# A change to a kernel

A Trainium2 kernel in raw Bass. Each change is traced through the code before it is run; then its result is given, and at the end why.

## The inputs

From the reference program:

~~~python
D_MODEL = 2048
BATCH = 1
SEQ = 256
DEPTH = 1
DEC_BATCH = 8
DEC_SEQ = 8
PAST_LEN = 2048
PAGE_SIZE = 128
N_HEADS_ATTN = 8
HEAD_DIM_QK = 64
HEAD_DIM_V = 2 * HEAD_DIM_QK
ATTN_WIDTH = N_HEADS_ATTN * HEAD_DIM_V
CONV_WIDTH = D_MODEL - ATTN_WIDTH
CONV_GROUPS = 8
CONV_KERNEL = 31
D_FF = 5632
D_PLE = 256
Q_BLOCK = 128
RMS_EPS = 1e-6
LN_EPS = 1e-5
NEG_INF = -1e30
QK_COLS = N_HEADS_ATTN * 2 * HEAD_DIM_QK
IN_COLS = 2 * QK_COLS + ATTN_WIDTH + 2 * CONV_WIDTH
POOL_NUM, POOL_DEN = 5, 4
kernel_name = "hymba_diffattn_conformer_step"
~~~

The reference program's inputs, by name, type and shape:

~~~text
x_prompt: float32 [1, 256, 2048]
x_sample: float32 [8, 8, 2048]
cache_k: float32 [1, 160, 128, 8, 128]
cache_v: float32 [1, 160, 128, 8, 128]
state_conv: float32 [1, 8, 30, 1024]
page_table: int32 [8, 16]
p_prompt: float32 [1, 1, 256, 256]
p_sample: float32 [1, 8, 8, 256]
g_ffn1: float32 [1, 2048]
w_ffn1_gate: float32 [1, 2048, 5632]
w_ffn1_up: float32 [1, 2048, 5632]
w_ffn1_down: float32 [1, 5632, 2048]
g_mix: float32 [1, 2048]
w_in: float32 [1, 2048, 5120]
lambda_q1: float32 [1, 64]
lambda_k1: float32 [1, 64]
lambda_q2: float32 [1, 64]
lambda_k2: float32 [1, 64]
g_subln: float32 [1, 128]
w_dw: float32 [1, 31, 1024]
b_dw: float32 [1, 1024]
g_conv_norm: float32 [1, 1024]
b_conv_norm: float32 [1, 1024]
w_out: float32 [1, 2048, 2048]
g_ffn2: float32 [1, 2048]
w_ffn2_gate: float32 [1, 2048, 5632]
w_ffn2_up: float32 [1, 2048, 5632]
w_ffn2_down: float32 [1, 5632, 2048]
g_ple: float32 [1, 2048]
w_ple_gate: float32 [1, 2048, 2048]
w_ple_proj: float32 [1, 256, 2048]
g_final: float32 [2048]
~~~

## The kernel

This version passes the check below. Parts that the changes do not touch are left out, as marked.

~~~python
from contextlib import ExitStack
import numpy as np
import concourse.bass as bass
from concourse import mybir
F32 = mybir.dt.float32
F32R = mybir.dt.float32r
I32 = mybir.dt.int32
ALU = mybir.AluOpType
ACT = mybir.ActivationFunctionType
AX = mybir.AxisListType
P = 128
D = 2048
SEQ = 256
NB = 8
TS = 8
NTOK = SEQ + NB * TS
KD = D // P
# ... lines 18 to 20 left out
HEADS = 8
# ... lines 22 to 26 left out
TAPS = 31
HIST = TAPS - 1
TAP_STEPS = TAPS + 1
# ... lines 30 to 38 left out
N_IN = 40
N_PRE = 8
N_WIN = N_IN - N_PRE
# ... lines 42 to 51 stand in the diff
RESTED = [sum(TAPS - n + 1 for n in POOL_TAPS[:c]) for c in range(9)]
S_FFN1 = 0
S_IN = S_FFN1 + N_FFN
# ... lines 55 to 61 left out
N_KEYS = NB * TS
KCOLS = PAST + NB * TS
EV0 = 4
G_FFN1, G_MIX, G_FFN2, G_PLE, G_FINAL = (KD * i for i in range(5))
G_CN = KD * 5
# ... lines 67 to 74 stand in the diff
V_AT = {8: (0,), 9: (1,), 10: (2,), 11: (3,), 12: (4, 5), 13: (6,), 14: (7,)}
# ... lines 76 to 83 stand in the diff
assert sorted(PROC) == list(range(N_WIN))
def splits_at(t):
    return slabs_at(t)[1:] + slabs_at(t + 1)[:1] if t >= 8 else slabs_at(t + 1)[:1]
def ring_order():
    order = [("S", 0)]
    for t in range(QUARTERS):
        it, q = divmod(t, GROUPS)
        b = it - LAG
        if it < NB:
            order += [("K", KV_SLOTS * it + 2 * q + e) for e in range(2)]
# ... lines 94 to 101 left out
def score_order():
    order = [(b, q) for b in range(2) for q in range(GROUPS)] + [(b, "new") for b in range(2)]
    return order + [(b, g) for b in range(2, NB) for g in (*range(GROUPS), "new")]
SCORE_AT = {what: n for n, what in enumerate(score_order())}
ORDER = ring_order()
RING_AT = {what: n for n, what in enumerate(ORDER)}
# ... lines 108 to 112 left out
def hymba_step(nc, x_t, slabs_ffn1, slabs_in, slabs_out, slabs_ffn2, slabs_ple, k_pool, v_pool, pages,
               state_ext, p_t, vecs, dw, lams, y_t, k_t, v_tok, conv_p, conv_s):
    ctx = ExitStack()
    with ctx:
# ... lines 117 to 122 left out
        def place(name, shape, dt=F32, offset=None):
            size = int(np.prod(shape[1:])) * 4
            size = (size + 31) // 32 * 32
            if offset is None:
# ... lines 127 to 151 left out
        sig = [place(f"sig{i}", [P, NTOK]) for i in range(2)]
        tmp = [place(f"tmp{i}", [P, NTOK]) for i in range(2)]
        gated = place("gated", [P, NTOK])
        ssq = place("ssq", [P, NTOK])
        rms = ssq
        rinv = place("rinv", [P, NTOK])
        ident = place("ident", [P, P])
        ones = place("ones", [P, P])
        vec = place("vec", [P, N_VEC])
        wdw = place("wdw", [P, 8, TAPS + 1])
        eps = place("eps", [P, 2])
# ... lines 163 to 187 left out
        y_c = place("y_c", [P, NTOK])
# ... lines 189 to 194 left out
        S = [place(f"S{i}", [P, KCOLS], offset=h_at + 4 * KCOLS * i) for i in range(2)]
# ... lines 196 to 198 left out
        wh_hi = [place(f"wh_hi{i}", [P, 8, P], F32R, offset=o) for i, o in enumerate(wh_at)]
        wh_lo = [place(f"wh_lo{i}", [P, 8, P], F32R, offset=o + 4 * 8 * P) for i, o in enumerate(wh_at)]
        def region(offset, end):
            cur = [offset]
            def put(name, shape, dt=F32):
                t = place(name, shape, dt, offset=cur[0])
                cur[0] += (int(np.prod(shape[1:])) * 4 + 31) // 32 * 32
                assert cur[0] <= end, name
# ... lines 207 to 212 left out
        Qb = [in_mid(f"Qb{i}", [P, HEADS, 32]) for i in range(QBUF)]
# ... lines 214 to 227 left out
        s_norm = [in_tab(f"s_norm{i}", [P, HEADS, n]) for i, n in enumerate((NTOK - SEQ - TS, TS))]
# ... lines 229 to 233 left out
        p_lo = place("p_lo", [P, PLE_K, NTOK], F32R, offset=p_at + 8 * PLE_K * NTOK)
        bank = [ctx.enter_context(nc.psum_tensor(f"bank{i}", [P, 512], F32)) for i in range(8)]
        NORM = bank[7]
# ... lines 237 to 242 stand in the diff
        vec_in = sem("vec_in")
        small_in = sem("small_in")
        state_in = sem("state_in")
# ... lines 246 to 290 left out
        conv_read = sem("conv_read")
        new_weighed = sem("new_weighed")
        v_turned = sem("v_turned")
        vtok_done = sem("vtok_done")
# ... lines 295 to 304 left out
        comb_mm = sem("comb_mm")
        o_done = sem("o_done")
# ... lines 307 to 321 left out
        mean_mm = sem("mean_mm")
        var_mm = sem("var_mm")
        ln_d = sem("ln_d")
        ln_sq = sem("ln_sq")
        ln_log = sem("ln_log")
# ... lines 327 to 341 left out
        xo_lo = sem("xo_lo")
# ... lines 343 to 349 left out
        X_FFN1, X_IN, X_FFN2, X_PLE = (KD * i for i in range(4))
        X_OF = {0: X_FFN1, 1: X_IN, 2: X_FFN2, 3: X_PLE}
        GAINS = {0: G_FFN1, 1: G_MIX, 2: G_FFN2, 3: G_PLE}
# ... lines 353 to 360 stand in the diff
        def window(b, head):
            flat = Qb[b % QBUF][:, :, :].rearrange("p h n -> p (h n)")
            at = 64 * (head // 2) + 16 * (head % 2)
# ... lines 364 to 366 left out
        def _(sp):
# ... lines 368 to 391 left out
            def two_pages(pool, pages_, slot):
                for e, page in enumerate(pages_):
# ... lines 394 to 409 left out
            for n, (kind, at) in enumerate(ORDER):
# ... lines 411 to 434 left out
            for j in range(RAW):
                sp.wait_ge(w_lo_done, S_OUT + OUT_SLOT.index(j) + 1)
# ... lines 437 to 456 left out
        def _(pool):
# ... lines 458 to 463 left out
            nc.gpsimd.memset(eps[:, 1:2], LN_EPS).then_inc(consts, 1)
# ... lines 465 to 467 left out
            def sum_squares(norm, last=True):
                def add(n, u):
                    pool.wait_ge(sq_done, KD * norm + n + 1)
                    pool.wait_ge(ssq_done, KD * norm + n)
                    nc.gpsimd.tensor_tensor(ssq[:, :], ssq[:, :], tmp[u][:, :], ALU.add).then_inc(ssq_done, 1)
                pool.wait_ge(sq_done, KD * norm + 1)
                nc.gpsimd.tensor_copy(ssq[:, :], tmp[0][:, :]).then_inc(ssq_done, 1)
# ... lines 475 to 487 left out
            def queries(b, taps=0):
                if b >= QBUF:
                    pool.wait_ge(new_scored, b - QBUF + 1)
                if taps:
                    pool.wait_ge(s_tapped, TAPPED[taps])
# ... lines 493 to 530 left out
            pool.wait_ge(k_read, HEADS)
            pool.dma_start(k_t, kT[:, :, :]).then_inc(stored, 16)
            def sample_taps(c):
# ... lines 534 to 543 left out
                nc.gpsimd.tensor_tensor(ys, tap_s[0][:, :, :], spread(TAPS), ALU.add).then_inc(s_tapped, 1)
# ... lines 545 to 552 left out
            for c in range(8):
# ... lines 554 to 556 left out
                if c == 2:
                    pool.wait_ge(vtok_done, HEADS)
                    pool.dma_start(v_tok[0:SEQ, :].rearrange("(a p) n -> p a n", p=P), vtok[:, 0:2, :]
                                   ).then_inc(stored, 16)
                    pool.dma_start(v_tok[SEQ:NTOK, :], vtok[P - NB * TS:P, 2, :]).then_inc(stored, 16)
            pool.wait_ge(ln_done, 8)
            pool.wait_ge(v_used, KV_SLOTS * NB)
# ... lines 564 to 570 stand in the diff
            sum_squares(4, last=False)
        @block.scalar
        def _(act):
# ... lines 574 to 584 left out
            def square(norm, n, buf):
# ... lines 586 to 588 left out
                nc.scalar.activation(tmp[buf][:, :], h[:, bass.ds(n, 1), :].rearrange("p o n -> p (o n)"),
                                     ACT.Square).then_inc(sq_done, 1)
            def root(norm):
                act.wait_ge(norm_mm, norm + 1)
                nc.scalar.activation(rms[:, :], NORM[:, 0:NTOK], ACT.Sqrt, bias=eps[:, 0:1],
# ... lines 594 to 601 left out
            def ffn_chunk(base, i, f_base, lag=None, norm_in=None, norm=None):
                s0 = base + FFN_SLABS * i
                def sigmoid(j):
                    if j < 8 and j % 2 == 0:
                        f = j // 2
                        act.wait_ge(gated_done, f_base + FPC * i + f + 1)
                        nc.scalar.activation(sig[f % 2][:, :], gated[:, :], ACT.Sigmoid).then_inc(sig_done, 1)
                for j in range(FFN_SLABS):
                    if not (norm_in == 0 and j == lag + 2):
                        split_next(base, 3 * i, j)
                    if j >= 9 and norm is not None:
# ... lines 613 to 616 left out
                    if norm_in is None or j > lag + 1:
# ... lines 618 to 624 left out
                    if j >= 8 and norm is not None:
# ... lines 626 to 652 left out
            def exp_tables():
                nc.scalar.preload_act_table_set("natural_log_exp_and_others")
            def sigmoid_tables():
                nc.scalar.preload_act_table_set("sigmoid_and_others")
# ... lines 657 to 667 left out
            def v_copy(j):
                act.wait_ge(v_turned, j + 1)
                nc.scalar.copy(vtok[:, :, P * j:P * j + P],
                               E_BANK[:, 0:3 * P].rearrange("p (a n) -> p a n", n=P)
                               ).then_inc(vtok_done, 1)
            def exp_scores(b, groups):
# ... lines 674 to 676 left out
                for g in groups:
                    cols = slice(512 * g, 512 * g + 512) if g < 4 else slice(PAST, KCOLS)
                    nc.scalar.activation(S[b % 2][:, cols], S[b % 2][:, cols], ACT.Exp,
                                         bias=e_bias[b % 2][:, g:g + 1],
                                         accum_out=l_part[b % 2][:, g:g + 1]).then_inc(exped, 1)
            def copy_ET(b, g):
                act.wait_ge(turned, PARTS * b + TURN_AT[g] + 1)
                if g == "new":
                    if b >= 2:
                        act.wait_ge(new_weighed, b - 1)
                    nc.scalar.copy(ET_new[b % 2][P - N_KEYS:P, :], T_BANK[P - N_KEYS:P, 0:P]).then_inc(et_done, 1)
                else:
                    if GROUPS * b + g >= 2:
# ... lines 690 to 700 left out
            def head_exps(hd):
                act.wait_ge(h_maxed, 2 * hd + 2)
                for m in range(2):
                    nc.scalar.activation(S_p[:, m, 0:P], S_p[:, m, 0:P], ACT.Exp,
                                         bias=head_max[:, 0, m:m + 1], accum_out=head_sum[:, 0, m:m + 1])
                for m in range(2):
                    e = nc.scalar.activation(S_p[:, m, P:3 * P], S_p[:, m, P:3 * P], ACT.Exp,
                                             bias=head_max[:, 1, m:m + 1], accum_out=head_sum[:, 1, m:m + 1])
# ... lines 709 to 720 left out
            def head_root(hd):
                act.wait_ge(sub_mm, hd + 1)
                nc.scalar.activation(head_sq[:, :], G_BANK[:, 0:SEQ], ACT.Ln, bias=eps[:, 0:1],
# ... lines 724 to 726 left out
            def conv_square(c):
                act.wait_ge(ln_d, c + 1)
                nc.scalar.activation(sig[1][:, :], tmp[1][:, :], ACT.Square).then_inc(ln_sq, 1)
            def conv_root(c):
# ... lines 731 to 737 stand in the diff
            def conv_sigmoid(c):
                act.wait_ge(ln_z, c + 1)
                nc.scalar.activation(sig[1][:, :], tmp[1][:, :], ACT.Sigmoid, bias=vec[:, B_CN + c:B_CN + c + 1]
                                     ).then_inc(ln_sig, 1)
            def glu_sigmoid(c):
                act.wait_ge(conv_read, 2 * c + 2)
                if c:
                    act.wait_ge(u_done, c)
                nc.scalar.activation(sig[0][:, :], gated[:, :], ACT.Sigmoid).then_inc(glu_sig, 1)
            def sample_square(part):
                act.wait_ge(o_done, (NB - 1, NB)[part])
                c0, c1 = S_PARTS[part]
                nc.scalar.activation(s_norm[part][:, :, :], oT[:, :, c0:c1], ACT.Square).then_inc(s_sqd, 1)
            def sample_root(part, out):
                act.wait_ge(s_mm, part + 1)
                n = HEADS * (S_PARTS[part][1] - S_PARTS[part][0])
                flat = s_norm[part][:, :, :].rearrange("p h n -> p (h n)")
                nc.scalar.activation(flat, out[:, 0:n], ACT.Ln, bias=eps[:, 0:1], scale=1.0 / P).then_inc(s_log, 1)
                act.wait_ge(s_log, part + 1)
                nc.scalar.activation(flat, flat, ACT.Exp, scale=-0.5).then_inc(s_r, 1)
            def conv_upper(c0, c1, name):
                act.wait_ge(half_mm, 2 * N_WIN)
                act.wait_ge(ln_done, c1)
                nc.scalar.copy(x_hi[:, HEADS + c0:HEADS + c1, 0:SEQ], u_p[:, c0:c1, 0:SEQ])
                nc.scalar.copy(x_hi[:, HEADS + c0:HEADS + c1, SEQ:NTOK].rearrange("p k (s t) -> p k s t", t=TS),
                               u_s[:, c0:c1, :, 0:TS]).then_inc(xo_hi, 1)
# ... lines 764 to 767 left out
            def sample_upper(part, name):
                c0, c1 = S_PARTS[part]
                act.wait_ge(s_done, part + 1)
                nc.scalar.copy(x_hi[:, 0:HEADS, c0:c1], oT[:, :, c0:c1]).then_inc(xo_hi, 1)
# ... lines 772 to 778 left out
            exp_tables()
            half_up(0)
            half_up(1)
            for t in range(FIRST_VALUES):
                for k in splits_at(t):
                    half_up(2 * PROC_AT[k])
                    half_up(2 * PROC_AT[k] + 1)
            exp_scores(0, (0, 1, 4, 2, 3))
# ... lines 787 to 793 stand in the diff
                if q == 0 and b >= 2:
                    out_read(b - 1)
                if first:
                    half_up(first[0])
                copy_ET(b, q)
                if t - 1 in V_AT:
                    v_copy(V_AT[t - 1][-1])
                if t == FIRST_VALUES + 7:
                    out_read(0)
                if turned_head is not None:
                    head_exps(turned_head)
# ... lines 805 to 812 stand in the diff
                    half_up(first[1])
                if q == 1:
# ... lines 815 to 853 stand in the diff
            sample_square(1)
            sample_root(1, H_BANK)
            sample_upper(1, "sample_b")
# ... lines 857 to 884 left out
            def gates(i, first, last):
                s0 = S_PLE + 2 + 4 * i
                def gate(j):
                    act.wait_ge(evacuated, E(s0 + j))
                    nc.scalar.activation(sig[j % 2][:, :], gated[:, :], ACT.Sigmoid).then_inc(sig_done, 1)
                for j in range(4):
# ... lines 891 to 896 left out
                    if first and j == 1:
                        root(3)
                        gate(0)
                    elif not (first and j == 0):
                        square(4, 4 * i + j - 1, (j - 1) % 2)
                    if first and j == 1:
                        square(4, 0, 0)
                    if not (first and j == 0):
                        gate(j)
# ... lines 906 to 911 left out
            exp_tables()
# ... lines 913 to 919 left out
            nc.scalar.activation(rinv[:, :], rms[:, :], ACT.Exp, scale=-0.5).then_inc(r_done, 1)
        @block.vector
        def _(dve):
# ... lines 923 to 945 left out
            def invert(norm):
                dve.wait_ge(rms_done, norm + 1)
                vt.reciprocal(rinv[:, :], rms[:, :]).then_inc(r_done, 1)
                dve.wait_ge(r_done, norm + 1)
            def ffn_chunk(base, i, f_base, lag=None, norm_in=None, norm=None):
                s0 = base + FFN_SLABS * i
                def evacuate(j):
# ... lines 953 to 962 left out
                    else:
# ... lines 964 to 966 left out
                        vt.tensor_tensor(gated[:, :], gated[:, :], sig[f % 2][:, :], ALU.mult).then_inc(silu_done, 1)
# ... lines 968 to 972 left out
                        vt.tensor_copy(mid_hi[:, f, :], tmp[f % 2][:, :]).then_inc(mid_hi_done, 1)
# ... lines 974 to 1067 left out
            def half_low(n):
                slot, _ = ring_full(("S", PROC[n // 2]))
                e = n % 2
                dve.wait_ge(wh_done, n + 1)
                vt.tensor_tensor(wh_lo[n % WBUF][:, :, :],
                                 ring[slot][:, 1024 * e:1024 * e + 1024].rearrange("p (k n) -> p k n", n=P),
                                 wh_hi[n % WBUF][:, :, :].bitcast(F32), ALU.subtract).then_inc(wl_done, 1)
# ... lines 1075 to 1081 left out
            def read_new(b):
                dve.wait_ge(new_scored, b + 1)
                if b >= 2:
                    dve.wait_ge(turned, PARTS * (b - 2) + TURN_AT["new"] + 1)
                vt.tensor_tensor_reduce(out=S[b % 2][:, PAST:KCOLS], in0=K_BANK[:, 0:N_KEYS],
                                        in1=new_tab[:, 56 - TS * b:56 - TS * b + N_KEYS], scale=1.0,
                                        scalar=-3.0e38, op0=ALU.add, op1=ALU.max,
                                        accum_out=g_max[b % 2][:, 4:5]).then_inc(s_read, 1)
            def maxima(b):
                dve.wait_ge(s_read, SCORE_AT[b, "new"] + 1)
                vt.tensor_tensor(g_top[:, :], g_max[b % 2][:, :], off_tab[:, :], ALU.add).then_inc(m_chain, 1)
                dve.wait_ge(m_chain, 2 * b + 1)
                vt.tensor_reduce(neg_max[:, :], g_top[:, :], AX.X, ALU.max, negate=True).then_inc(m_chain, 1)
                dve.wait_ge(m_chain, 2 * b + 2)
                if b >= 2:
                    dve.wait_ge(exped, PARTS * (b - 1))
                vt.tensor_scalar(e_bias[b % 2][:, :], off_tab[:, :], neg_max[:, :], None, ALU.add).then_inc(maxed, 1)
# ... lines 1099 to 1105 left out
            def out_store(b):
                dve.wait_ge(comb_mm, b + 1)
                at = N_KEYS * (b % 2)
                vt.tensor_copy(oT[:, :, SEQ + TS * b:SEQ + TS * b + TS].rearrange("p (j s) q -> p s j q", s=2),
                               E_BANK[:, at:at + N_KEYS].rearrange("p (s j q) -> p s j q", s=2, q=TS)
                               ).then_inc(o_done, 1)
            def read_k(j):
                dve.wait_ge(half_mm, 2 * PROC_AT[j] + 2)
                vt.tensor_tensor(kT[:, j, :], (G_BANK if j % 2 else D_BANK)[:, 0:NTOK], rinv[:, :], ALU.mult
                                 ).then_inc(k_read, 1)
            def read_v(j):
                dve.wait_ge(half_mm, 2 * PROC_AT[8 + j] + 2)
                if j:
                    dve.wait_ge(v_turned, j)
                vt.tensor_tensor(v_buf[:, :], E_BANK[:, 0:NTOK], rinv[:, :], ALU.mult).then_inc(v_read, 1)
            def read_value(c):
                dve.wait_ge(half_mm, 2 * PROC_AT[16 + 2 * c] + 2)
                vt.tensor_tensor(tmp[0][:, :], D_BANK[:, 0:NTOK], rinv[:, :], ALU.mult).then_inc(conv_read, 1)
            def read_gate(c):
                dve.wait_ge(half_mm, 2 * PROC_AT[17 + 2 * c] + 2)
                vt.tensor_tensor(gated[:, :], D_BANK[:, 0:NTOK], rinv[:, :], ALU.mult).then_inc(conv_read, 1)
            def glu(c):
                dve.wait_ge(glu_sig, c + 1)
                vt.tensor_tensor(u_p[:, c, HIST:HIST + SEQ], tmp[0][:, 0:SEQ], sig[0][:, 0:SEQ], ALU.mult)
                vt.tensor_tensor(u_s[:, c, :, HIST:HIST + TS],
                                 tmp[0][:, SEQ:NTOK].rearrange("p (s t) -> p s t", t=TS),
                                 sig[0][:, SEQ:NTOK].rearrange("p (s t) -> p s t", t=TS), ALU.mult
                                 ).then_inc(u_done, 1)
            def taps(c, first, end):
                y = (y_c[:, 0:SEQ], y_odd[:, :])
                if first == 0:
                    dve.wait_ge(u_done, c + 1)
                    if c:
                        dve.wait_ge(ln_d, c)
                def w(k):
                    return wdw[:, c, k:k + 1]
                def u(k):
                    return u_p[:, c, k:k + SEQ]
                for k in range(first, end):
                    if k == 0:
                        vt.tensor_scalar(y[0], u(0), w(0), w(TAPS), ALU.mult, ALU.add).then_inc(tapped, 1)
                    elif k == 1:
                        vt.tensor_scalar(y[1], u(1), w(1), None, ALU.mult).then_inc(tapped, 1)
                    else:
                        dve.wait_ge(tapped, TAP_STEPS * c + k - 1)
                        vt.scalar_tensor_tensor(out=y[k % 2], in0=u(k), scalar=w(k), in1=y[k % 2], op0=ALU.mult,
                                                op1=ALU.add).then_inc(tapped, 1)
                if end == TAPS:
                    dve.wait_ge(tapped, TAP_STEPS * c + TAPS)
                    vt.tensor_tensor(y[0], y[0], y[1], ALU.add).then_inc(tapped, 1)
            def conv_center(c):
# ... lines 1157 to 1163 stand in the diff
                vt.scalar_tensor_tensor(out=tmp[1][:, :], in0=tmp[1][:, :], scalar=vec[:, G_CN + c:G_CN + c + 1],
                                        in1=rms[:, :], op0=ALU.mult, op1=ALU.mult).then_inc(ln_z, 1)
            def conv_swish(c):
                beta = vec[:, B_CN + c:B_CN + c + 1]
                dve.wait_ge(ln_sig, c + 1)
                vt.scalar_tensor_tensor(out=u_p[:, c, 0:SEQ], in0=tmp[1][:, 0:SEQ], scalar=beta,
                                        in1=sig[1][:, 0:SEQ], op0=ALU.add, op1=ALU.mult)
                vt.scalar_tensor_tensor(out=u_s[:, c, :, 0:TS],
                                        in0=tmp[1][:, SEQ:NTOK].rearrange("p (s t) -> p s t", t=TS), scalar=beta,
                                        in1=sig[1][:, SEQ:NTOK].rearrange("p (s t) -> p s t", t=TS),
                                        op0=ALU.add, op1=ALU.mult).then_inc(ln_done, 1)
            def head_read(hd):
# ... lines 1176 to 1178 left out
                for m, src in enumerate((G_BANK, H_BANK)):
# ... lines 1180 to 1184 left out
            def head_weights(hd):
# ... lines 1186 to 1191 left out
                for i, cols in enumerate(blocks_):
# ... lines 1193 to 1195 left out
                for i, cols in enumerate(blocks_):
# ... lines 1197 to 1210 left out
            def conv_lower(c0, c1, name):
                dve.wait_ge(xo_hi, XO[name])
                k = slice(HEADS + c0, HEADS + c1)
                vt.tensor_tensor(x_lo[:, k, 0:SEQ], u_p[:, c0:c1, 0:SEQ], x_hi[:, k, 0:SEQ].bitcast(F32),
                                 ALU.subtract)
                vt.tensor_tensor(x_lo[:, k, SEQ:NTOK].rearrange("p k (s t) -> p k s t", t=TS),
                                 u_s[:, c0:c1, :, 0:TS],
                                 x_hi[:, k, SEQ:NTOK].bitcast(F32).rearrange("p k (s t) -> p k s t", t=TS),
                                 ALU.subtract).then_inc(xo_lo, 1)
            def sample_rest(c):
                for n, k in enumerate(range(POOL_TAPS[c], TAPS)):
                    rows = u_s[:, c, :, k:k + TS]
                    if n == 0:
                        vt.tensor_scalar(y_rest[:, :, :], rows, wdw[:, c, k:k + 1], None, ALU.mult
                                         ).then_inc(s_rest, 1)
                    else:
                        dve.wait_ge(s_rest, RESTED[c] + n)
                        vt.scalar_tensor_tensor(out=y_rest[:, :, :], in0=rows, scalar=wdw[:, c, k:k + 1],
                                                in1=y_rest[:, :, :], op0=ALU.mult, op1=ALU.add).then_inc(s_rest, 1)
            def sample_added(c):
                dve.wait_ge(s_tapped, TAPPED[c + 1])
                dve.wait_ge(s_rest, RESTED[c + 1] - 1)
                ys = y_c[:, SEQ:NTOK].rearrange("p (s t) -> p s t", t=TS)
                vt.tensor_tensor(ys, y_s[c % 2][:, :, :], y_rest[:, :, :], ALU.add).then_inc(s_rest, 1)
            def heads_lower(h0, h1, name):
                dve.wait_ge(xo_hi, XO[name])
                vt.tensor_tensor(x_lo[:, h0:h1, 0:SEQ], oT[:, h0:h1, 0:SEQ],
                                 x_hi[:, h0:h1, 0:SEQ].bitcast(F32), ALU.subtract).then_inc(xo_lo, 1)
            def sample_lower(part, name):
                c0, c1 = S_PARTS[part]
                dve.wait_ge(xo_hi, XO[name])
                vt.tensor_tensor(x_lo[:, 0:HEADS, c0:c1], oT[:, :, c0:c1], x_hi[:, 0:HEADS, c0:c1].bitcast(F32),
                                 ALU.subtract).then_inc(xo_lo, 1)
# ... lines 1244 to 1247 left out
            half_low(0)
            half_low(1)
            tables()
            dve.wait_ge(h_kept, 16)
            for t in range(FIRST_VALUES):
                it, q = divmod(t, GROUPS)
                if t < 7:
                    read_scores(it, q)
                for k in splits_at(t):
                    half_low(2 * PROC_AT[k])
                    half_low(2 * PROC_AT[k] + 1)
                read_k(t)
            read_scores(1, 3)
            for b in range(2):
                read_new(b)
                maxima(b)
            dve.wait_ge(state_in, 16)
            dve.wait_ge(small_in, 16 * N_SMALL)
            dve.wait_ge(consts, 2)
# ... lines 1267 to 1290 stand in the diff
                    read_scores(it, q)
                if q == 0 and b == 2:
# ... lines 1293 to 1346 stand in the diff
                    half_low(n)
                if q == 2:
                    inverse_sums(b)
# ... lines 1350 to 1366 stand in the diff
            sample_scale(1)
            sample_lower(1, "sample_b")
            slab_lower(1)
# ... lines 1370 to 1405 left out
            def gates(i, first, last):
                s0 = S_PLE + 2 + 4 * i
                def gate(j):
# ... lines 1409 to 1412 left out
                    vt.tensor_tensor(sig[j % 2][:, :], tile_of(proj, n), sig[j % 2][:, :], ALU.mult
                                     ).then_inc(silu_done, 1)
                    dve.wait_ge(silu_done, 88 + n + 1)
                    vt.tensor_tensor(tile_of(h, n), tile_of(h, n), sig[j % 2][:, :], ALU.add).then_inc(h_done, 1)
                for j in range(4):
# ... lines 1418 to 1420 left out
                    if first and j == 1:
                        invert(3)
                        gate(0)
                    if not (first and j == 0):
                        gate(j)
# ... lines 1426 to 1436 left out
        def _(pe):
            mm = nc.tensor.matmul
# ... lines 1439 to 1452 left out
            def sum_features(norm):
                pe.wait_ge(ssq_done, KD * norm + KD)
                mm(NORM[:, 0:NTOK], ones[:, :], ssq[:, :], start=True, stop=True).then_inc(norm_mm, 1)
            def ffn_chunk(base, i, f_base, norm, lag):
                s0 = base + FFN_SLABS * i
                first = isinstance(i, int)
                for j in range(8):
# ... lines 1460 to 1467 left out
                    dense(s0 + j, j, j, x_base=X_OF[norm] if first and j == 0 else None, x=X_BUF[norm],
                          half=1 if first and s0 + j == 0 else None)
                    if first and j == lag:
# ... lines 1471 to 1498 left out
            mm(H_BANK[:, 0:1], ones[0:1, :], lam_s[0:1, 5:6], start=True, stop=True).then_inc(lam_mm, 1)
            pe.wait_ge(evacuated, E(S_IN + 7))
            def pages_of(slot):
                return ring[slot][:, :].rearrange("p (g h k) -> p g h k", g=2, h=HEADS)
# ... lines 1503 to 1507 left out
            def half_of(n, out):
                hi, lo = wh_hi[n % WBUF], wh_lo[n % WBUF]
                pe.wait_ge(wl_done, n + 1)
                for i in range(8):
                    x = 8 * (n % 2) + i
                    mm(out, hi[:, i, :], x_hi[:, x, :], start=x == 0, stop=False)
                    mm(out, hi[:, i, :], x_lo[:, x, :], start=False, stop=False)
                    m = mm(out, lo[:, i, :], x_hi[:, x, :], start=False, stop=x == KD - 1)
                m.then_inc(half_mm, 1)
            def k_slab(j):
                if j >= 2:
                    pe.wait_ge(k_read, j - 1)
                for e in range(2):
                    half_of(2 * PROC_AT[j] + e, (G_BANK if j % 2 else D_BANK)[:, 0:NTOK])
            def v_half(j, e):
                if e == 0 and j:
                    pe.wait_ge(vtok_done, j)
                half_of(2 * PROC_AT[8 + j] + e, E_BANK[:, 0:NTOK])
            def conv_half(k, e):
                if e == 0:
                    c, gate = divmod(k - 2 * HEADS, 2)
                    if c == 0 and not gate:
# ... lines 1530 to 1537 stand in the diff
                    v_half(k - HEADS, e)
                else:
                    conv_half(k, e)
            def v_turn(j):
                pe.wait_ge(v_read, j + 1)
                for a, t0 in enumerate((0, P, NTOK - P)):
                    e = nc.tensor.transpose(E_BANK[:, P * a:P * a + P], v_buf[:, t0:t0 + P], ident[:, :])
                e.then_inc(v_turned, 1)
            def score(b, q):
# ... lines 1547 to 1550 left out
                for e2 in range(2):
                    keys = arrived(("K", KV_SLOTS * b + 2 * q + e2))
                    for odd_head in range(2):
                        for j in range(4):
                            head = 2 * j + odd_head
                            e = mm(K_BANK[32 * j:32 * j + 32, 256 * e2:256 * e2 + 256], window(b, head),
                                   keys[:, :, head, :], start=odd_head == 0, stop=odd_head == 1)
                    e.then_inc(k_used, 1)
            def score_new(b):
                pe.wait_ge(s_read, SCORE_AT[b, "new"])
                pe.wait_ge(k_read, HEADS)
                for odd_head in range(2):
                    for j in range(4):
                        head = 2 * j + odd_head
                        e = mm(K_BANK[32 * j:32 * j + 32, 0:N_KEYS], window(b, head), kT[:, head, SEQ:NTOK],
# ... lines 1566 to 1579 left out
            def weigh(b, g):
# ... lines 1581 to 1583 left out
                for e2 in range(2):
                    values = arrived(("V", KV_SLOTS * b + 2 * g + e2))
                    for i in range(2):
                        first = g == 0 and e2 == 0 and i == 0
                        last = g == 3 and e2 == 1 and i == 1
                        for j in range(4):
                            e = mm(O_BANK[b % 2][32 * j:32 * j + 32, 0:2 * P], ET[g % 2][:, 2 * e2 + i, 32 * j:32 * j + 32],
                                   values[:, i, 2 * j:2 * j + 2, :], start=first, stop=last, skip_group_check=True)
                    e.then_inc(v_used, 1)
            def weigh_new(b):
                pe.wait_ge(et_done, PARTS * b + TURN_AT["new"] + 1)
                pe.wait_ge(vtok_done, HEADS)
                for j in range(4):
                    e = mm(O_BANK[b % 2][32 * j:32 * j + 32, 0:2 * P], ET_new[b % 2][P - N_KEYS:P, 32 * j:32 * j + 32],
                           vtok[P - N_KEYS:P, 2, 2 * P * j:2 * P * j + 2 * P], start=False, stop=False,
                           skip_group_check=True)
                e.then_inc(new_weighed, 1)
            def combine(b):
                pe.wait_ge(o_read, b + 1)
                if b == 0:
                    pe.wait_ge(cchain, 20)
                if b >= 2:
                    pe.wait_ge(o_done, b - 1)
                for odd_head in range(2):
                    at = N_KEYS * (b % 2) + 32 * odd_head
                    e = mm(E_BANK[:, at:at + 32], O_n[:, odd_head, :],
                           comb[:, odd_head, :, :].rearrange("p j q -> p (j q)"), start=True, stop=True)
                e.then_inc(comb_mm, 1)
            def head_scores(hd):
                if hd == 0:
                    pe.wait_ge(k_read, HEADS)
# ... lines 1615 to 1618 left out
                for m, out in enumerate((G_BANK, H_BANK)):
                    rows = slice(QD * m, QD * m + QD)
                    for cols, keys_n, qs in ((0, P, 0), (P, 2 * P, P)):
                        e = mm(out[:, cols:cols + keys_n], qT[rows, hd, qs:qs + P], kT[rows, hd, 0:keys_n],
# ... lines 1623 to 1629 left out
            def head_values(hd):
                pe.wait_ge(h_wT, hd + 1)
                pe.wait_ge(vtok_done, hd + 1)
                v = [vtok[:, t, P * hd:P * hd + P] for t in range(2)]
                mm(H_BANK[:, 0:P], v[0], wT_p[:, 0:P], start=True, stop=True)
                mm(H_BANK[:, P:2 * P], v[0], wT_p[:, P:2 * P], start=True, stop=False)
                mm(H_BANK[:, P:2 * P], v[1], wT_p[:, 2 * P:3 * P], start=False, stop=True).then_inc(h_pv, 1)
            def head_sum(hd):
                pe.wait_ge(sub_sqd, hd + 1)
                mm(G_BANK[:, 0:SEQ], ones[:, :], head_sq[:, :], start=True, stop=True).then_inc(sub_mm, 1)
# ... lines 1640 to 1652 stand in the diff
                mm(out[:, 0:HEADS * (S_PARTS[part][1] - S_PARTS[part][0])], ones[:, :], sq, start=True, stop=True
                   ).then_inc(s_mm, 1)
            for t in range(FIRST_VALUES):
                if t == 7:
                    k_slab(t)
                score(*divmod(t, GROUPS))
                if t < 7:
                    k_slab(t)
            score_new(0)
            score_new(1)
# ... lines 1663 to 1669 stand in the diff
                    score(it, q)
                if q == 0 and b >= 2:
                    combine(b - 1)
                turn(b, q)
                if t - 1 in V_AT:
                    v_turn(V_AT[t - 1][-1])
                if ended_head is not None:
                    head_values(ended_head)
                if slabs:
# ... lines 1679 to 1686 stand in the diff
                    score_new(it)
                if t == FIRST_VALUES + 7:
# ... lines 1689 to 1691 left out
                if ended_head is not None and not slabs:
                    head_sum(ended_head)
                if begun_head is not None:
                    head_scores(begun_head)
                if turned_head is not None:
                    head_turn(turned_head)
                if q == 1:
                    turn(b, "new")
                if q == 2 and b >= 2:
# ... lines 1701 to 1708 stand in the diff
                    for e in range(2):
                        any_half(slabs[1], e)
            b = NB - 1
            combine(b - 1)
            turn(b, 0)
# ... lines 1714 to 1723 stand in the diff
            weigh(b, 2)
            weigh(b, 3)
            for j in range(4):
                pe.wait_ge(w_lo_done, S_OUT + j + 1)
                if j == 0:
                    pe.wait_ge(s_read, PARTS * NB)
                    pe.wait_ge(xo_lo, XO["conv_a"])
                elif j == 2:
                    pe.wait_ge(et_done, PARTS * NB)
                for n, k in enumerate(OUT_ORDER):
                    if j == 0:
                        if n == 2:
                            combine(NB - 1)
                        if k in FIRST_USE:
                            pe.wait_ge(xo_lo, XO[FIRST_USE[k]])
# ... lines 1739 to 1773 left out
            mm(NORM[:, 0:NTOK], ones[:, :], ssq[:, :], start=True, stop=False)
            pe.wait_ge(sq_done, KD * 4 + KD)
            mm(NORM[:, 0:NTOK], ones[:, :], tmp[1][:, :], start=False, stop=True).then_inc(norm_mm, 1)
# ... lines 1777 to 1791 left out
def kernel(**inp):
# ... lines 1793 to 1803 left out
    gate = as_slab(blocks(a["w_ple_gate"][0], KD, KD).transpose(1, 0, 2, 3))
# ... lines 1805 to 1845 left out
    return tuple(np.ascontiguousarray(o) for o in out)
~~~

## The check

Each version is built for the chip and then run in the instruction-level simulator with its race detector on. The run must end, and the outputs must be finite and agree with the reference within bounds. A version can fail by a data race, a semaphore race, a deadlock, NaN or inf, wrong values, a read of memory that it has not written, or a refusal by the build. The simulator fills memory that was never written with NaN and refuses most reads of bytes that still belong to an earlier tile.

## Change 1, to the kernel above

~~~diff
--- before.py
+++ after.py
@@ -42,10 +42,8 @@
 RING = 5
 WBUF = 3
 GROUPS = PAGES // 4
-PERIOD = 3
 LAG = 2
 FIRST_VALUES = GROUPS * LAG
-FIRST_CONV = FIRST_VALUES + 2
 QUARTERS = GROUPS * (NB + LAG)
 POOL_TAPS = (27,) * 7 + (16,)
 TAPPED = [sum(POOL_TAPS[:c]) for c in range(9)]
@@ -67,8 +65,19 @@
 B_CN = G_CN + 8
 G_SUB = B_CN + 8
 N_VEC = G_SUB + 1
-def conv_step(t):
-    return divmod(t - FIRST_CONV, PERIOD)
+CONV_AT = (10, 13, 16, 18, 21, 23, 26, 29)
+MEAN_AT = tuple(t + 5 for t in CONV_AT)
+TAPS_AT = tuple(tuple(range(max(CONV_AT[c] + 2, MEAN_AT[c - 1] if c else 0), MEAN_AT[c])) for c in range(8))
+def tile_at(times, t):
+    return times.index(t) if t in times else None
+def taps_at(t):
+    for c, quarters in enumerate(TAPS_AT):
+        if t in quarters:
+            n, i = len(quarters), quarters.index(t)
+            first, end = TAPS * i // n, TAPS * (i + 1) // n
+            cuts = [first + (end - first) * k // 5 for k in (0, 2, 3, 5)]
+            return c, list(zip(cuts, cuts[1:])), i == n - 1
+    return None
 HEAD_AT = (11, 13, 16, 18, 21, 23, 26, 28)
 def head_at(t):
     return HEAD_AT.index(t) if t in HEAD_AT else None
@@ -76,8 +85,8 @@
 def slabs_at(t):
     if t < 8:
         return (t,)
-    c, r = conv_step(t)
-    conv = (16 + 2 * c + r,) if 0 <= c < 8 and r < 2 else ()
+    value, gate = tile_at(CONV_AT, t), tile_at(CONV_AT, t - 1)
+    conv = (16 + 2 * value,) if value is not None else (17 + 2 * gate,) if gate is not None else ()
     return conv + tuple(8 + j for j in V_AT.get(t, ()))
 PROC = [k for t in range(QUARTERS) for k in slabs_at(t)]
 PROC_AT = {k: p for p, k in enumerate(PROC)}
@@ -237,6 +246,7 @@
         K_BANK, T_BANK, E_BANK = bank[0], bank[2], bank[3]
         O_BANK = (bank[4], bank[1])
         D_BANK, G_BANK, H_BANK = bank[5], bank[6], bank[7]
+        STATS = E_BANK[:, 2 * N_KEYS:2 * N_KEYS + NTOK]
         def sem(name):
             return ctx.enter_context(nc.semaphore(name))
         x_in = [sem(f"x_in{c}") for c in range(4)]
@@ -353,8 +363,8 @@
         X_BUF = {0: (x_hi, x_lo), 1: (x_hi, x_lo), 2: (x2_hi, x2_lo), 3: (x_hi, x_lo)}
         OUT_ORDER = list(range(HEADS, KD)) + list(range(HEADS))
         S_PARTS = ((SEQ, NTOK - TS), (NTOK - TS, NTOK))
-        XO = {"conv_a": 1, "heads_a": 2, "conv_b": 3, "conv_c": 4, "sample_a": 5, "sample_b": 6}
-        FIRST_USE = {HEADS + 4: "conv_b", KD - 1: "conv_c", 0: "sample_b"}
+        XO = {"conv_a": 1, "heads_a": 2, "conv_b": 3, "sample_a": 4, "sample_b": 5}
+        FIRST_USE = {HEADS + 4: "conv_b", 0: "sample_b"}
         def ring_full(what):
             n = RING_AT[what]
             return n % RING, 16 * (n // RING + 1)
@@ -564,7 +574,7 @@
             pool.dma_start(conv_p, u_p[:, :, SEQ:SEQ + HIST]).then_inc(conv_stored, 16)
             pool.dma_start(conv_s, u_s[:, :, :, :]).then_inc(conv_stored, 16)
             pool.wait_ge(conv_stored, 16 * 2)
-            pool.wait_ge(xo_lo, XO["conv_c"])
+            pool.wait_ge(xo_lo, XO["conv_b"])
             pool.dma_start(p_raw[:, :, :], p_t).then_inc(p_in, 16)
             for norm in (2, 3):
                 sum_squares(norm)
@@ -731,7 +741,7 @@
                 act.wait_ge(var_mm, c + 1)
                 if c:
                     act.wait_ge(ln_z, c)
-                nc.scalar.activation(rms[:, :], D_BANK[:, 0:NTOK], ACT.Ln, bias=eps[:, 1:2],
+                nc.scalar.activation(rms[:, :], STATS, ACT.Ln, bias=eps[:, 1:2],
                                      scale=1.0 / P).then_inc(ln_log, 1)
                 act.wait_ge(ln_log, c + 1)
                 nc.scalar.activation(rms[:, :], rms[:, :], ACT.Exp, scale=-0.5).then_inc(ln_r, 1)
@@ -787,7 +797,8 @@
             for t in range(FIRST_VALUES, QUARTERS - GROUPS):
                 it, q = divmod(t, GROUPS)
                 b = it - LAG
-                c, r = conv_step(t)
+                value, gate, glued = (tile_at(CONV_AT, t - n) for n in range(3))
+                meant, scaled_c, swished = (tile_at(MEAN_AT, t - n) for n in range(3))
                 begun_head, turned_head, ended_head = head_at(t), head_at(t - 1), head_at(t - 2)
                 first = [2 * PROC_AT[k] + e for k in splits_at(t)[:1] for e in range(2)]
                 second = [2 * PROC_AT[k] + e for k in splits_at(t)[1:] for e in range(2)]
@@ -805,8 +816,8 @@
                 if ended_head is not None:
                     head_out(ended_head)
                 exp_scores(it - 1, ((0,), (1, 4), (2,), (3,))[q])
-                if r == 2 and 0 <= c - 1 < 7:
-                    conv_square(c - 1)
+                if meant is not None:
+                    conv_square(meant)
                 if ended_head is not None:
                     head_root(ended_head)
                 if first:
@@ -815,39 +826,33 @@
                     copy_ET(b, "new")
                 if turned_head is not None:
                     head_copy(turned_head)
-                if r == 1:
+                if gate is not None or scaled_c is not None:
                     sigmoid_tables()
-                    if 0 <= c < 8:
-                        glu_sigmoid(c)
-                    if 0 <= c - 2 < 7:
-                        conv_sigmoid(c - 2)
+                    if scaled_c is not None:
+                        conv_sigmoid(scaled_c)
+                    if gate is not None:
+                        glu_sigmoid(gate)
                     exp_tables()
                 if len(V_AT.get(t, ())) == 2:
                     v_copy(V_AT[t][0])
-                if r == 2 and 0 <= c - 1 < 7:
-                    conv_root(c - 1)
+                if meant is not None:
+                    conv_root(meant)
                 for n in second:
                     half_up(n)
+                if t == 32:
+                    conv_upper(0, 4, "conv_a")
                 if t == 33:
-                    conv_upper(0, 4, "conv_a")
-                if t == 34:
                     heads_upper(0, HEADS, "heads_a")
             b = NB - 1
             out_read(b - 1)
             copy_ET(b, 0)
             copy_ET(b, 1)
-            conv_upper(4, 7, "conv_b")
             copy_ET(b, "new")
-            conv_square(7)
+            conv_upper(4, 8, "conv_b")
             copy_ET(b, 2)
-            conv_root(7)
-            sigmoid_tables()
-            conv_sigmoid(7)
-            exp_tables()
             sample_square(0)
             slab_upper(0)
             copy_ET(b, 3)
-            conv_upper(7, 8, "conv_c")
             sample_root(0, G_BANK)
             sample_upper(0, "sample_a")
             out_read(b)
@@ -1157,7 +1162,7 @@
                 dve.wait_ge(mean_mm, c + 1)
                 if c:
                     dve.wait_ge(ln_done, c)
-                vt.scalar_tensor_tensor(out=tmp[1][:, :], in0=D_BANK[:, 0:NTOK], scalar=-1.0 / P, in1=y_c[:, :],
+                vt.scalar_tensor_tensor(out=tmp[1][:, :], in0=STATS, scalar=-1.0 / P, in1=y_c[:, :],
                                         op0=ALU.mult, op1=ALU.add).then_inc(ln_d, 1)
             def conv_scale(c):
                 dve.wait_ge(ln_r, c + 1)
@@ -1267,24 +1272,26 @@
             for t in range(FIRST_VALUES, QUARTERS - GROUPS):
                 it, q = divmod(t, GROUPS)
                 b = it - LAG
-                c, r = conv_step(t)
+                value, gate, glued = (tile_at(CONV_AT, t - n) for n in range(3))
+                meant, scaled_c, swished = (tile_at(MEAN_AT, t - n) for n in range(3))
                 begun_head, turned_head, ended_head = head_at(t), head_at(t - 1), head_at(t - 2)
                 first = [2 * PROC_AT[k] + e for k in splits_at(t)[:1] for e in range(2)]
                 second = [2 * PROC_AT[k] + e for k in splits_at(t)[1:] for e in range(2)]
                 new_scores = q == GROUPS - 1 and it < NB
+                double = len(V_AT.get(t, ())) == 2
+                tapped_c, ranges, ends = taps_at(t) or (None, (), False)
+                if meant is not None:
+                    sample_added(meant)
                 if t - 1 in V_AT:
                     read_v(V_AT[t - 1][-1])
-                if r == 0 and 0 <= c - 2 < 7:
-                    conv_scale(c - 2)
+                if scaled_c is not None:
+                    conv_scale(scaled_c)
                 if head_at(t - 3) is not None:
                     head_scale(head_at(t - 3))
-                if r == 2:
-                    if 0 <= c - 1 < 7:
-                        sample_added(c - 1)
-                    if 0 <= c - 2 < 7:
-                        conv_swish(c - 2)
-                    if 0 <= c < 8:
-                        glu(c)
+                if swished is not None:
+                    conv_swish(swished)
+                if glued is not None:
+                    glu(glued)
                 if first:
                     half_low(first[0])
                 if it < NB:
@@ -1293,54 +1300,31 @@
                     out_store(0)
                 if q == 1 and b >= 2:
                     out_store(b - 1)
-                if r == 0 and 0 <= c - 1 < 8:
-                    taps(c - 1, 8, 13)
-                if r == 1 and 0 <= c - 1 < 8:
-                    taps(c - 1, 17, 21)
-                if r == 2 and 0 <= c - 1 < 7:
-                    conv_center(c - 1)
+                if meant is not None:
+                    conv_center(meant)
+                for n0, n1 in ranges[:1]:
+                    taps(tapped_c, n0, n1)
                 if turned_head is not None:
                     head_weights(turned_head)
                 if first:
                     half_low(first[1])
-                if r == 0:
-                    if 0 <= c - 1 < 8:
-                        taps(c - 1, 13, 15)
-                    if 0 <= c < 8:
-                        read_value(c)
-                    for n in second[:1]:
-                        half_low(n)
-                    if new_scores:
-                        read_new(it)
-                        maxima(it)
-                    if 0 <= c - 1 < 8:
-                        taps(c - 1, 15, 17)
-                if r == 1:
-                    if 0 <= c - 1 < 8:
-                        taps(c - 1, 21, 27)
-                    if 0 <= c < 8:
-                        read_gate(c)
-                    for n in second[:1]:
-                        half_low(n)
-                    if new_scores:
-                        read_new(it)
-                        maxima(it)
-                    if 0 <= c - 1 < 8:
-                        taps(c - 1, 27, TAPS)
-                        sample_rest(c - 1)
-                if r == 2:
-                    double = len(V_AT.get(t, ())) == 2
-                    if double:
-                        read_v(V_AT[t][0])
-                    if new_scores:
-                        read_new(it)
-                        maxima(it)
-                    if 0 <= c < 8 and not double:
-                        taps(c, 0, 4)
-                    for n in second[:1]:
-                        half_low(n)
-                    if 0 <= c < 8:
-                        taps(c, 0 if double else 4, 8)
+                for n0, n1 in ranges[1:2]:
+                    taps(tapped_c, n0, n1)
+                if value is not None:
+                    read_value(value)
+                if gate is not None:
+                    read_gate(gate)
+                if double:
+                    read_v(V_AT[t][0])
+                for n in second[:1]:
+                    half_low(n)
+                if new_scores:
+                    read_new(it)
+                    maxima(it)
+                for n0, n1 in ranges[2:]:
+                    taps(tapped_c, n0, n1)
+                if ends:
+                    sample_rest(tapped_c)
                 if begun_head is not None:
                     head_read(begun_head)
                 for n in second[1:]:
@@ -1350,17 +1334,12 @@
                 if t == 34:
                     conv_lower(0, 4, "conv_a")
             b = NB - 1
-            conv_swish(6)
-            sample_added(7)
+            conv_swish(7)
             heads_lower(0, HEADS, "heads_a")
             out_store(b - 1)
-            conv_center(7)
-            conv_scale(7)
-            conv_lower(4, 7, "conv_b")
+            conv_lower(4, 8, "conv_b")
             inverse_sums(b)
             slab_lower(0)
-            conv_swish(7)
-            conv_lower(7, 8, "conv_c")
             sample_scale(0)
             sample_lower(0, "sample_a")
             out_store(b)
@@ -1530,8 +1509,6 @@
                         pe.wait_ge(k_read, HEADS)
                     else:
                         pe.wait_ge(conv_read, 2 * c + gate)
-                    if c >= 2:
-                        pe.wait_ge(ln_log, c - 1)
                 half_of(2 * PROC_AT[k] + e, D_BANK[:, 0:NTOK])
             def any_half(k, e):
                 if k < 2 * HEADS:
@@ -1640,13 +1617,13 @@
             def conv_mean(c):
                 pe.wait_ge(tapped, TAP_STEPS * c + TAP_STEPS)
                 pe.wait_ge(s_rest, RESTED[c + 1])
-                pe.wait_ge(conv_read, min(2 * (c + 2), 2 * HEADS))
+                pe.wait_ge(vtok_done, HEADS)
                 if c:
                     pe.wait_ge(ln_log, c)
-                mm(D_BANK[:, 0:NTOK], ones[:, :], y_c[:, :], start=True, stop=True).then_inc(mean_mm, 1)
+                mm(STATS, ones[:, :], y_c[:, :], start=True, stop=True).then_inc(mean_mm, 1)
             def conv_var(c):
                 pe.wait_ge(ln_sq, c + 1)
-                mm(D_BANK[:, 0:NTOK], ones[:, :], sig[1][:, :], start=True, stop=True).then_inc(var_mm, 1)
+                mm(STATS, ones[:, :], sig[1][:, :], start=True, stop=True).then_inc(var_mm, 1)
             def sample_sum(part, out):
                 pe.wait_ge(s_sqd, part + 1)
                 sq = s_norm[part][:, :, :].rearrange("p h n -> p (h n)")
@@ -1663,7 +1640,8 @@
             for t in range(FIRST_VALUES, QUARTERS - GROUPS):
                 it, q = divmod(t, GROUPS)
                 b = it - LAG
-                c, r = conv_step(t)
+                value, gate, glued = (tile_at(CONV_AT, t - n) for n in range(3))
+                meant, scaled_c, swished = (tile_at(MEAN_AT, t - n) for n in range(3))
                 begun_head, turned_head, ended_head = head_at(t), head_at(t - 1), head_at(t - 2)
                 slabs = slabs_at(t)
                 if it < NB:
@@ -1679,8 +1657,8 @@
                     any_half(slabs[0], 0)
                     if ended_head is not None:
                         head_sum(ended_head)
-                if r == 2 and 0 <= c - 1 < 7:
-                    conv_mean(c - 1)
+                if meant is not None:
+                    conv_mean(meant)
                 if slabs:
                     any_half(slabs[0], 1)
                 if q == GROUPS - 1 and it < NB:
@@ -1701,8 +1679,8 @@
                     weigh_new(b)
                 if len(V_AT.get(t, ())) == 2:
                     v_turn(V_AT[t][0])
-                if r == 2 and 0 <= c - 1 < 7:
-                    conv_var(c - 1)
+                if meant is not None:
+                    conv_var(meant)
                 if t == FIRST_VALUES + 7:
                     combine(0)
                 if len(slabs) == 2:
@@ -1714,10 +1692,8 @@
             turn(b, 1)
             weigh(b, 0)
             turn(b, "new")
-            conv_mean(7)
             turn(b, 2)
             weigh(b, 1)
-            conv_var(7)
             weigh_new(b)
             turn(b, 3)
             sample_sum(0, G_BANK)
~~~

### Trace

**Step 1. Hunks in order.**
- Constants: `PERIOD` and `FIRST_CONV` go. `conv_step` becomes `CONV_AT`, `MEAN_AT`, `TAPS_AT`, `tile_at`, `taps_at`.
- - `slabs_at`: conv slabs move to new quarters.
- `STATS`: columns 128..447 of `E_BANK` (bank 3).
- `XO`/`FIRST_USE`: `conv_c` goes, sample counts become 4 and 5; Pool's `xo_lo` wait becomes `conv_b`.
- ACT: `conv_root` reads `STATS`; new times for square, root and sigmoids; the two uppers move to t=32 and 33; the tail is shorter.
- DVE: `conv_center` reads `STATS`; `sample_added` moves first; taps come in ranges; the tail is shorter.
- PE: the `ln_log` wait leaves `conv_half`; mean and variance go to `STATS`; `conv_mean` waits on `vtok_done` instead of `conv_read`; tail calls go.

**Step 2. Schedule by hand.** `QUARTERS` is 40 and the loop runs t=8..35. `MEAN_AT` = 15, 18, 21, 23, 26, 28, 31, 34. `TAPS_AT` = 12–14, 15–17, 18–20, 21–22, 23–25, 26–27, 28–30, 31–33. Slabs: t=10 (16,10), 11 (17,11), 12 (12,13), 13 (18,14), 14 (19,15), 15 none, 16 (20), 17 (21), 18 (22), 19 (23), ... 29 (30), 30 (31). Each of 0..31 occurs once, so the `PROC` assert holds. Scale 7 and sigmoid 7 fall at t=35, inside the loop; swish 7 would be t=36 and is called after it. No tile is lost.

**Step 3. Tap ranges.** t=12: 0..10, cuts 0,4,6,10. t=14: 20..31, cuts 20,24,26,31. Two-quarter tile 3: 0..15 with cuts 0,6,9,15, then 15..31 with 15,21,24,31. All are contiguous, with one `first == 0` and one `end == TAPS` per tile, so 32 increments each, matching `TAP_STEPS`. The wait `TAP_STEPS * c + k - 1` covers tap k-2, the writer of `y[k % 2]`.

**Step 4. Is `y_c` overwritten too soon?** Tile 1's first taps share t=15 with `conv_center(0)`. DVE issues the center first and `dve.wait_ge(ln_d, c)` guards the taps; `ln_d` follows `mean_mm`, so PE has read `y_c` too. `y_rest`: `sample_rest(c)` runs at MEAN-1 and `sample_added(c)` at MEAN; the next rest comes behind `conv_center(c)`, whose `mean_mm` wait follows PE's `s_rest` wait in `conv_mean(c)`, so the add is complete. Counts: four rests plus one add gives 5 per tile, and 15+1 for tile 7, as `RESTED` says.

**Step 5. Does the moved `sample_added` make a cycle?** At t=15 it precedes `read_v(7)`. It needs `sample_taps(0)`, fed by `glu(0)` at t=12. Pool's `vtok_done` wait sits in iteration c == 2, behind tile 0. New glu quarters 12, 15, 18, 20, 23, 25, 28, 31 are never later than the old 12+3c, and the adds are never later either. Pool's query lines are partly left out; moving both earlier adds no printed cycle.

**Step 6. Two-quarter gaps, tiles 2 and 3.** At t=23 DVE runs `conv_swish(2)` before `conv_center(3)`, which waits `ln_done` 3 before writing `tmp[1]`. `conv_square(3)` waits `ln_d` 4, hence follows swish 2's read of `sig[1]`. `tmp[0]`: at t=18 `glu(2)` precedes `read_value(3)` on DVE, and `taps(2, 0, 4)` between them waits `u_done` 3, which covers the reads in `glu(2)`. `gated`: DVE waited `glu_sig` in `glu(2)` before `read_gate(3)` at t=19. `rms`: `conv_root` waits `ln_z, c`.

**Step 7. Removed waits on D_BANK.** Mean and variance no longer touch it. `conv_half` still waits `conv_read, 2 * c + gate`, so every earlier read of the bank is complete. `ln_log` is not needed there.

**Step 8. STATS bytes.** First write: `conv_mean(0)`, t=15. In this loop the earlier users of those columns are `v_half`, `read_v`, `v_turn` and `v_copy`; `pe.wait_ge(vtok_done, HEADS)` covers them. ACT reaches `v_copy(7)` before `conv_square(0)`, so the wait can be met. Later trips: `ln_log, c` orders `conv_root(c-1)` and, through `ln_sq`, the center read. `conv_var` waits `ln_sq`. `combine` writes columns 0..127 only (64*(b%2)+32+32), and STATS ends at 448 of 512. A `start=True` clears bits over the bank, but all these are closed single matmuls; nothing is mid-accumulation.

**Step 9. Bank 3 across engines.** At t=15 PE issues `conv_var(0)` and then `combine(0)`, whose printed waits are `o_read` and `cchain`. ACT may be in `conv_root(0)` reading `STATS`. Nothing printed orders them, and they share bank and quadrants. Likewise at t=21 `conv_mean(2)` may write while DVE's `out_store(2)` reads. The Trainium skill's PSUM page says such pairs raise PSUM_COLLISION whatever the columns, so on silicon this is a real hazard.

Would the check report it? In the kernel as given, `combine(1)` at t=16 waits only `o_read` 2 (its `o_done` wait starts at b=2), while `out_store(0)` is issued by DVE at t=16 (`if q == 0 and b == 2:`). One writes columns 64..127 and the other reads 0..63 of bank 3, with no printed order. That version passes, which suggests that disjoint columns are not reported, though `out_read`'s waits are left out and a check by actual overlap remains possible. The bytes are disjoint; the bank pairing stays the open risk.

**Step 10. ACT/DVE/PE cycles.** `conv_square` waits on `conv_center`, which waits on `conv_mean`, which needs `sample_added` at the top of DVE's quarter. `head_root` follows `conv_square`, and its `head_sum` does not wait on it. At t=19 `conv_sigmoid(1)` now precedes `glu_sigmoid(3)`; `conv_scale(1)` is early on DVE. Half buffers at t=12: `half_low(32)` follows `read_v(4)`, which ACT's `v_copy(4)` needs before `half_up(32)`; the order agrees.

**Step 11. Tail.** `xo_hi` and `xo_lo` both go conv_a, heads_a, conv_b, sample_a, sample_b: 1..5. `conv_upper(0,4)` at t=32 waits `half_mm` 64 (last slab at t=30) and `ln_done` 4 (t=25). `conv_upper(4,8)` waits `ln_done` 8 from `conv_swish(7)`, first on DVE after the loop, fed by ACT at t=35. Copying 4..8 together covers x 12..15; `FIRST_USE` guards 12 with conv_b. `heads_upper` at t=33 follows `head_scale(7)` at t=31; its wait is left out.

**Step 12. Weighing.** No lost tile, cycle, uncovered byte or illegal operand was found. The riskiest access is `STATS` in the bank that `combine` shares; its bytes are closed by `vtok_done, HEADS` and `ln_log, c`, and its columns are apart from `combine`'s. An ordering check per bank would make it a data race, the leading alternative. The forecast is a pass.

Verdict before the run: it passes the check (chance of passing: 66 in 100).

### Result

The version failed with a data race.

~~~text
PsumBankConflict: PSUM bank conflict (core 0): Activation READ(bank3) and the earlier PE WRITE(bank3) both use PSUM bank 3, partitions 0-31, and nothing orders them: the earlier instruction is PE instruction #8191 and engine Activation is only synchronized with PE instructions through #8189.
Prior Instruction I-13146 :  PE Matmult out=[dt.float32@bank3_set+32:[[512, 128], [1, 32]]] in=[dt.float32@comb_134_set+32:[[64, 128], [1, 32]], dt.float32@O_n_133_set+128:[[256, 128], [1, 128]]] start_tensor_calc=True stop_tensor_calc=True tile_size=(128, 128) tile_position=(0, 0)  update:S[comb_mm]++1
Current Instruction I-5991 : ACT Activation wait:S[var_mm]>=1 out=[dt.float32@ssq_72_set:[[320, 128], [1, 320]]] in=[dt.float32@bank3_set+128:[[512, 128], [1, 320]], dt.float32@eps_78_set+1:[[2, 128], [1, 1]], 0.0078125, 0] func=ActivationFunctionType.Ln  update:S[ln_log]++1
~~~

## Trying a fix

Step 9 found this pair: combine(0)'s E_BANK write, PE #8191 (comb_mm), against conv_root(0)'s STATS read, the ACT Ln waiting var_mm>=1. Combines need ln_log; means need out_store's o_done. At t=28 combine(4) must follow conv_var(5), since out_store(4) comes only at t=29.

~~~diff
--- before.py
+++ after.py
@@ -1578,4 +1578,5 @@
             def combine(b):
                 pe.wait_ge(o_read, b + 1)
+                pe.wait_ge(ln_log, max(1, sum(m <= GROUPS * (b + LAG + 1) for m in MEAN_AT)))
                 if b == 0:
                     pe.wait_ge(cchain, 20)
@@ -1621,4 +1622,5 @@
                 if c:
                     pe.wait_ge(ln_log, c)
+                    pe.wait_ge(o_done, (MEAN_AT[c] - 1) // GROUPS - LAG)
                 mm(STATS, ones[:, :], y_c[:, :], start=True, stop=True).then_inc(mean_mm, 1)
             def conv_var(c):
@@ -1647,5 +1649,5 @@
                 if it < NB:
                     score(it, q)
-                if q == 0 and b >= 2:
+                if q == 0 and b >= 2 and meant is None:
                     combine(b - 1)
                 turn(b, q)
@@ -1682,4 +1684,6 @@
                 if meant is not None:
                     conv_var(meant)
+                    if q == 0 and b >= 2:
+                        combine(b - 1)
                 if t == FIRST_VALUES + 7:
                     combine(0)
~~~

Combines 0 to 7 wait ln_log 1, 1, 2, 4, 6, 7, 8, 8; means 1 to 7 wait o_done 2, 3, 3, 4, 4, 5, 6. These are the roots and combines already issued, so bank 3 changes hands in order, including DVE against Activation. Each producer precedes the next dependent step, so no printed cycle appears. The main risks are waits in left-out lines and another bank pair that the first report hid. Chance of passing: 80 in 100.

The patched version passed the check.

The pass confirms that the added waits settle bank 3 in the simulator; the patched version was not run on a chip. The patch cures the fault. The reason the try gives for moving `combine(4)`, that `out_store(4)` comes only at t=29, is false: DVE's `conv_scale(5)` already precedes `out_store(4)`. The move is needed only because the patch makes `combine(4)` wait for `ln_log` 6, which `conv_root(5)` raises after `conv_var(5)`; ahead of `conv_var(5)` on PE, that wait could never be met. With a count of 5 the old place would also be ordered by the printed waits. `combine(1)` against `out_store(0)` at t=16 still has no printed order, so for that pair nothing beyond the pass itself can be read from the printed lines.

## Why change 1 failed

Two engines need an order whenever they use one PSUM bank and quadrant, even at disjoint columns: the Trainium skill's page on PSUM says that such access at the same time raises `PSUM_COLLISION` and that readers mostly get wrong data. On a chip this version is therefore at risk, though it was not run there. Before the change the statistics stood in `D_BANK[:, 0:NTOK]`, bank 5, apart from `combine`.

The trace in hindsight. Step 9 reached the exact pair and then set it aside: "That version passes, which suggests that disjoint columns are not reported". The inference rests on `combine(1)` against `out_store(0)`, though the step itself noted that `out_read`'s waits are left out. So that pair shows nothing about the checker's granularity; whether something unseen orders it stays open. ACT issues `out_read(0)` before `conv_root(meant)`, so if `out_read` is what raises `o_read`, as the names suggest though those lines are left out, the `o_read` wait could not cover the root's read.

Step 8 sorted the sharing by bytes and closed it on "columns 0..127 only"; step 12 repeated that as the closing reason.

Step 9's second pair, `conv_mean(2)` at t=21 against `out_store(2)`, was rightly seen, though no run shows the failing version reaching it. The patched version orders it with `o_done` 3. For the other tiles `conv_mean`'s `s_rest` wait already helps: `sample_added` stands at the top of DVE's quarter, behind the earlier `out_store` calls. At t=28 `conv_var(5)` and `out_store(4)` are ordered even in the failing version: DVE issues `conv_scale(5)` first at t=29, and its wait on `ln_r` follows `conv_var(5)`.

To carry over. When a change moves a result into a PSUM bank that another stage already uses, list every engine's accesses to that bank and quadrant and find what orders each pair on different engines, directly or through other waits, disjoint columns included. A passing kernel whose waits are partly unprinted does not show that the checker tolerates such a pair.
